# A change to a kernel

A Trainium2 kernel in Tile. Each change is traced through the code before it is run; then its result is given, and at the end why.

## The inputs

From the reference program:

~~~python
D_MODEL = 1024
BATCH = 1
SEQ = 256
DEPTH = 1
HEAD_DIM = 64
BLOCK = 128
DIL_PATTERNS = ((128, 1), (512, 4), (2048, 16))
N_DIL_GROUPS = 3
DIL_HEADS_PER_GROUP = 8
DIL_HEADS = N_DIL_GROUPS * DIL_HEADS_PER_GROUP
DIL_WIDTH = DIL_HEADS * HEAD_DIM
DIL_MERGED = DIL_HEADS_PER_GROUP * HEAD_DIM
SWA_WINDOW = 128
SWA_Q_HEADS = 16
SWA_KV_HEADS = 2
SWA_Q_WIDTH = SWA_Q_HEADS * HEAD_DIM
SWA_KV_WIDTH = SWA_KV_HEADS * HEAD_DIM
IN_WIDTHS = (DIL_WIDTH, DIL_WIDTH, DIL_WIDTH, SWA_Q_WIDTH, SWA_KV_WIDTH, SWA_KV_WIDTH, D_MODEL, D_MODEL)
IN_WIDTH = sum(IN_WIDTHS)
MOE_GROUPS = 4
EXPERTS_PER_GROUP = 8
N_EXPERTS = MOE_GROUPS * EXPERTS_PER_GROUP
TOP_K = 2
D_EXPERT = 512
RMS_EPS = 1e-6
kernel_name = 'hybrid_dilated_swa_sink_hiermoe_block'
_drawn_inputs = setup_inputs
def setup_inputs(seed: int = 0) -> dict:
    key = jax.random.key(seed)
    ks = jax.random.split(key, 20)
    f32 = jnp.float32
    def nrm(k, shape, fan_in):
        return jax.random.normal(k, shape, f32) * (fan_in ** -0.5)
    return {
        'x': jax.random.normal(ks[0], (BATCH, SEQ, D_MODEL), f32),
        'g_mix': 1.0 + 0.05 * jax.random.normal(ks[1], (DEPTH, D_MODEL), f32),
        'w_in': nrm(ks[2], (DEPTH, D_MODEL, IN_WIDTH), D_MODEL),
        'sinks': jax.random.normal(ks[3], (DEPTH, SWA_Q_HEADS), f32),
        'w_br_dil': nrm(ks[4], (DEPTH, DIL_MERGED, D_MODEL), DIL_MERGED),
        'w_br_swa': nrm(ks[5], (DEPTH, SWA_Q_WIDTH, D_MODEL), SWA_Q_WIDTH),
        'w_out': nrm(ks[6], (DEPTH, D_MODEL, D_MODEL), D_MODEL),
        'g_ffn': 1.0 + 0.05 * jax.random.normal(ks[7], (DEPTH, D_MODEL), f32),
        'w_group': nrm(ks[8], (DEPTH, D_MODEL, MOE_GROUPS), D_MODEL),
        'b_group': 0.01 * jax.random.normal(ks[9], (DEPTH, MOE_GROUPS), f32),
        'w_router': nrm(ks[10], (DEPTH, D_MODEL, N_EXPERTS), D_MODEL),
        'b_router': 0.01 * jax.random.normal(ks[11], (DEPTH, N_EXPERTS), f32),
        'w_e_gate': nrm(ks[12], (DEPTH, N_EXPERTS, D_MODEL, D_EXPERT), D_MODEL),
        'w_e_up': nrm(ks[13], (DEPTH, N_EXPERTS, D_MODEL, D_EXPERT), D_MODEL),
        'w_e_down': nrm(ks[14], (DEPTH, N_EXPERTS, D_EXPERT, D_MODEL), D_EXPERT),
        'g_final': 1.0 + 0.05 * jax.random.normal(ks[15], (D_MODEL,), f32),
    }
def setup_inputs(seed=0):
    import zlib
    import numpy as np
    out = dict(_drawn_inputs(seed))
    spreads = {}
    factors = {'b_group': 6.28, 'b_router': 3.94}
    for name, (base, spread) in spreads.items():
        noise = np.random.default_rng([zlib.crc32(name.encode()), seed]).standard_normal(out[name].shape)
        drawn = base * np.exp(spread * noise) if base else spread * noise
        out[name] = __import__('jax').numpy.asarray(drawn.astype(out[name].dtype))
    for name, factor in factors.items():
        out[name] = (out[name] * factor).astype(out[name].dtype)
    return out
~~~

## The kernel

This version passes the check below.

~~~python
from contextlib import ExitStack
import numpy as np
import concourse.bass as bass
import concourse.tile as tile
from concourse import mybir
from concourse._compat import with_exitstack
F32 = mybir.dt.float32
F32R = mybir.dt.float32r
I32 = mybir.dt.int32
U32 = mybir.dt.uint32
AF = mybir.ActivationFunctionType
ALU = mybir.AluOpType
AX = mybir.AxisListType
P = 128
T = 256
D = 1024
NT = T // P
NK = D // P
EPS = 1e-6
NE = 32
NG = 4
HID = 512
CAP = 32
REP = P // CAP
DIL_UNITS = (1, 4, 16)
DIL_BACK = (128, 128, 128)
O_QD, O_KD, O_VD, O_QS, O_KS, O_VS, O_GD, O_GS = 0, 1536, 3072, 4608, 5632, 5760, 5888, 6912
BIG = 1e30
NSLOT = 25
WARM = 6
def _constants():
    p = np.arange(P)[:, None]
    c = np.arange(2 * P)[None, :]
    d0 = p - c[:, :P]
    d1 = p + P - c
    def dist(delta, unit, back, ratio):
        ok = (delta >= 0) & (delta % unit == 0) & (delta <= back * unit)
        return np.where(ok, delta * ratio, BIG)
    ratio = [2.0 ** (-8.0 * g / 3.0) for g in range(3)]
    cols = []
    for h in range(2):
        tok = 4 * (p % 64) + 2 * h + p // 64
        cols.append(dist(tok - (4 * (c % 64) + c // 64), DIL_UNITS[0], DIL_BACK[0], ratio[0]))
        for g in (1, 2):
            cols.append(dist(4 * (p % 64 - c[:, :64]), DIL_UNITS[g], DIL_BACK[g], ratio[g]))
    swa = [dist(d0, 1, 127, 1.0), dist(d1, 1, 127, 1.0)]
    big = np.concatenate(cols, axis=1)
    ident = np.eye(P)
    tri = (p < np.arange(P)[None, :]).astype(np.float64)
    ones = np.ones((P, P))
    count = np.tile(np.arange(1, CAP + 1)[None, :], (P, REP))
    eidx = np.tile(np.arange(NE)[None, :], (P, 1))
    gwt = np.tile(np.array([8.0, 4.0, 2.0, 1.0])[None, :], (P, 1))
    half = np.arange(P) // 64
    qd = np.stack([-0.125 / _sig_dil(2 * a + half) for a in range(4)], axis=1)
    qs = np.stack([-0.125 / _sig_swa(2 * a + half) for a in range(8)], axis=1)
    small = np.concatenate([ident, tri, ones, count, eidx, gwt, qd, qs] + swa, axis=1)
    return small.astype(np.float32), big.astype(np.float32)
def _sig_dil(i):
    return 2.0 ** (-(i + 1) / 3.0)
def _sig_swa(h):
    return 2.0 ** (-(h + 1) / 2.0)
C_ID, C_TRI, C_ONE, C_CNT, C_EIX, C_GWT, C_QD, C_QS, C_SWA = 0, 128, 256, 384, 512, 544, 548, 552, 560
C_SMALL = 944
C_BIG = 768
@with_exitstack
def tile_hybrid_block(
    ctx: ExitStack,
    tc: tile.TileContext,
    x, g_mix, w_in, sinks, w_br_dil, w_br_swa, w_out, g_ffn, w_group, b_group,
    w_router, b_router, w_e_gate, w_e_up, w_e_down, g_final, c_small, c_big, out,
):
    nc = tc.nc
    x, w_in, out = x[0], w_in[0], out[0]
    w_br_dil, w_br_swa, w_out = w_br_dil[0], w_br_swa[0], w_out[0]
    w_group, w_router = w_group[0], w_router[0]
    w_e_gate, w_e_up, w_e_down = w_e_gate[0], w_e_up[0], w_e_down[0]
    sb = ctx.enter_context(tc.tile_pool(name="sb", bufs=1))
    ps = ctx.enter_context(tc.tile_pool(name="ps", bufs=1, space=bass.MemoryType.PSUM))
    V, A, PE, SP = nc.vector, nc.scalar, nc.tensor, nc.sync
    def slot(i, shape, name, dt=F32):
        return sb.tile(shape, dt, tag=f"s{i}", name=name)
    quad = [ps.tile([P, 512], F32, tag=f"quad{g}", name=f"quad{g}") for g in range(4)]
    def bank(tag, shape, name):
        return ps.tile(shape, F32, tag=tag, name=name)
    def by_class(ap):
        return ap.rearrange("p (c j) -> p c j", c=4)
    def in_order(ap):
        return ap.rearrange("p (j c) -> p c j", c=4)
    x_rows = x.rearrange("(j c) d -> c j d", c=4)
    out_rows = out.rearrange("(j c) d -> c j d", c=4)
    def mm(o, lhsT, rhs, start, stop):
        return PE.matmul(o, lhsT, rhs, start=start, stop=stop, skip_group_check=True)
    xt = slot(0, [P, NT, D], "xt")
    cs = sb.tile([P, C_SMALL], F32, tag="cs", name="cs")
    ident = cs[:, C_ID:C_ID + P]
    grow = sb.tile([8, P], F32, tag="ct1", name="grow")
    frow = sb.tile([4, 2 * P], F32, tag="ct0", name="frow")
    SP.dma_start(xt[:, 0, :], x_rows[0:2])
    A.dma_start(ident, c_small[:, C_ID:C_ID + P])
    SP.dma_start(xt[:, 1, :], x_rows[2:4])
    A.dma_start(grow, g_mix[0].rearrange("(k p) -> k p", p=P))
    warm = sb.tile([P, 2], F32, tag="warm", name="warm")
    nc.gpsimd.memset(warm[:, 0:1], 1.0)
    nc.gpsimd.memset(warm[:, 1:2], EPS)
    eps = warm[:, 1:2]
    wout = sb.tile([P, 1], F32, tag="wout", name="wout")
    A.activation(wout, warm[:, 0:1], AF.Sqrt)
    spin = slot(24, [P, T], "spin")
    V.memset(spin[:, 0:T], 0.0)
    spun = bank("V", [P, 512], "spun")
    for _ in range(WARM):
        mm(spun[:, 0:T], spin[:, 0:P], spin[:, 0:T], True, True)
    class Stream:
        def __init__(self, items):
            self.items, self.tiles, self.n, self.free = items, {}, 0, [16, 17, 18, 19]
        def load(self):
            if self.n >= len(self.items):
                return
            src, k0, nk, c0, ncol = self.items[self.n]
            s = self.free.pop(0)
            t = slot(s, [P, 4, 512], f"w{self.n}")
            step = 2 if self.n == 0 else nk
            for j in range(0, nk, step):
                SP.dma_start(
                    t[:, j:j + step, :ncol],
                    src[(k0 + j) * P:(k0 + j + step) * P, c0:c0 + ncol].rearrange("(k p) c -> p k c", p=P),
                )
            self.tiles[self.n] = (t, s)
            self.n += 1
    units = []
    items = []
    def unit(src, nk, c0, ncol, kind, arg=None):
        first = len(items)
        for k0 in range(0, nk, 4):
            items.append((src, k0, min(4, nk - k0), c0, ncol))
        units.append(dict(first=first, nk=nk, ncol=ncol, kind=kind, arg=arg))
    for g in (1, 2, 0):
        unit(w_in, 8, O_QD + 512 * g, 512, "qd", g)
        unit(w_in, 8, O_KD + 512 * g, 512, "kd", g)
        unit(w_in, 8, O_VD + 512 * g, 512, "vd", g)
    unit(w_in, 8, O_KS, 256, "kvs")
    for j in range(2):
        unit(w_in, 8, O_QS + 512 * j, 512, "qs", j)
    for j in range(2):
        unit(w_in, 8, O_GD + 512 * j, 512, "gd", j)
    for j in range(2):
        unit(w_in, 8, O_GS + 512 * j, 512, "gs", j)
    for j in range(2):
        unit(w_br_dil, 4, 512 * j, 512, "brd", j)
    for j in range(2):
        unit(w_br_swa, 8, 512 * j, 512, "brs", j)
    for j in range(2):
        unit(w_out, 8, 512 * j, 512, "out", j)
    stream = Stream(items)
    for _ in range(4):
        stream.load()
    SP.dma_start(cs[:, P:], c_small[:, P:])
    SP.dma_start(frow, g_ffn[0].rearrange("(k c) -> k c", c=2 * P))
    cb = slot(9, [P, C_BIG], "cb")
    SP.dma_start(cb, c_big)
    sink = sb.tile([P, 16], F32, tag="sink", name="sink")
    SP.dma_start(sink, sinks[0:1, :].to_broadcast([P, 16]))
    wr = sb.tile([P, 4, 2, NG + NE], F32, tag="wr", name="wr")
    with nc.allow_non_contiguous_dma(reason="router weights: rows of 16 and 128 bytes, once"):
        for k2 in range(4):
            SP.dma_start(
                wr[:, k2, :, 0:NG], w_group[k2 * 256:(k2 + 1) * 256, :].rearrange("(p r) c -> p r c", r=2))
            SP.dma_start(
                wr[:, k2, :, NG:], w_router[k2 * 256:(k2 + 1) * 256, :].rearrange("(p r) c -> p r c", r=2))
    rb = sb.tile([P, NG + NE], F32, tag="rb", name="rb")
    SP.dma_start(rb[:, 0:NG], b_group[0:1, :].to_broadcast([P, NG]))
    SP.dma_start(rb[:, NG:], b_router[0:1, :].to_broadcast([P, NE]))
    conv_next = [0, 0]
    wtiles = {}
    wslot = {}
    def convert(order=lambda i: i):
        u, kp = conv_next
        if u >= len(units):
            return
        un = units[u]
        n, half = un["first"] + kp // 2, kp % 2
        while stream.n <= n:
            stream.load()
        raw, s = stream.tiles[n]
        nk = 2
        ncol = un["ncol"]
        w = slot(12 + convert.count % 4, [P, 2, 2, 512], f"wh{u}_{kp}", F32R)
        wslot[(u, kp)] = 12 + convert.count % 4
        convert.count += 1
        r = raw[:, 2 * half:2 * half + nk, :ncol]
        order(A.copy(w[:, 0, :, :ncol], r))
        order(V.tensor_tensor(
            out=w[:, 1, :, :ncol], in0=r, in1=w[:, 0, :, :ncol].bitcast(F32), op=ALU.subtract))
        wtiles[(u, kp)] = w
        last = kp == un["nk"] // 2 - 1
        if half == 1 or last:
            if stream.n < len(items):
                stream.free.append(s)
                stream.load()
            else:
                release(s)
        conv_next[:] = [u + 1, 0] if last else [u, kp + 1]
    convert.count = 0
    small = {}
    def sm(name, shape, dt=F32):
        return sb.tile(shape, dt, tag=name, name=name)
    def rstd_of(dst, ssq):
        A.activation(dst, ssq, AF.Sqrt, scale=1.0 / D, bias=eps)
        V.reciprocal(dst, dst)
    ht = slot(1, [P, NT, D], "ht")
    ssq = sm("ssq", [P, 2, 2])
    rs0 = sm("rs0", [P, 2])
    diag = sb.tile([P, 1024], F32, tag="PT", name="diag")
    hT_hi = slot(2, [P, NK, T], "hT_hi", F32R)
    hT_lo = slot(3, [P, NK, T], "hT_lo", F32R)
    pin = tc.keep_in_program_order
    gcol = sm("gcol", [P, 8])
    fcol = sm("fcol", [P, 4, 2])
    for t in range(NT):
        pin(A.activation(ht[:, t, 0:512], xt[:, t, 0:512], AF.Square, accum_out=ssq[:, t, 0:1]))
        pin(V.tensor_tensor_reduce(out=ht[:, t, 512:D], in0=xt[:, t, 512:D], in1=xt[:, t, 512:D], scale=1.0,
                                   scalar=0.0, op0=ALU.mult, op1=ALU.add, accum_out=ssq[:, t, 1:2]))
        if t == 1:
            gps = bank("A1", [P, 512], "gps")
            PE.transpose(gps[:, 0:8], grow, ident[0:8, 0:8])
            pin(V.tensor_copy(gcol, gps[:, 0:8]))
        pin(V.tensor_tensor(out=ssq[:, t, 0:1], in0=ssq[:, t, 0:1], in1=ssq[:, t, 1:2], op=ALU.add))
        rstd_of(rs0[:, t:t + 1], ssq[:, t, 0:1])
        pin(V.tensor_scalar(diag[:, t * P:(t + 1) * P], ident, rs0[:, t:t + 1], None, op0=ALU.mult))
    hps = [bank(b, [P, 512], f"hps{b}")[:, 0:T] for b in ("T", "V", "A0")] + [quad[k][:, 0:T] for k in range(4)]
    def turn(k):
        for t in range(NT):
            mm(hps[k][:, t * P:(t + 1) * P], xt[:, t, k * P:(k + 1) * P], diag[:, t * P:(t + 1) * P], True, True)
    for k in range(7):
        turn(k)
    for kq in range(4):
        convert(pin)
        for k in (2 * kq, 2 * kq + 1):
            pin(A.activation(hT_hi[:, k, :], hps[k], AF.Copy, scale=gcol[:, k:k + 1]))
            pin(V.scalar_tensor_tensor(
                out=hT_lo[:, k, :], in0=hps[k], scalar=gcol[:, k:k + 1],
                in1=hT_hi[:, k, :].bitcast(F32), op0=ALU.mult, op1=ALU.subtract))
            if k == 0:
                hps.append(bank("T", [P, 512], "hps7")[:, 0:T])
                turn(7)
    fps = bank("T", [P, 512], "fps")
    for r in range(2):
        PE.transpose(fps[:, 4 * r:4 + 4 * r], frow[:, r::2], ident[0:4, 0:4])
    V.tensor_copy(fcol.rearrange("p k r -> p r k"), fps[:, 0:8].rearrange("p (r k) -> p r k", r=2))
    qa = slot(4, [P, 2, 4, T], "qa", F32R)
    ka = slot(22, [P, 2, 4, T], "ka", F32R)
    kal = slot(21, [P, 4, T], "kal", F32R)
    qk = [None] + [slot(4 + g, [P, 2, 4, T], f"qk{g}") for g in (1, 2)]
    vd = [slot(7 + t, [P, 3, 512], f"v{t}") for t in range(NT)]
    kx = sb.tile([P, 2, T], F32R, tag="yh", name="kx")
    kxl = sb.tile([P, 2, T], F32R, tag="kxl", name="kxl")
    vst = sb.tile([P, 2, P], F32, tag="yl", name="vs")
    vs = [vst[:, t, :] for t in range(NT)]
    qs = [slot((10, 1)[b], [P, 8, T], f"qs{b}", F32R) for b in range(2)]
    yd = slot(11, [P, 2, 4, T], "yd", F32R)
    late = {}
    bankn = [0]
    def acc():
        bankn[0] ^= 1
        return bank(f"A{bankn[0]}", [P, 512], f"acc{acc.n}")
    acc.n = 0
    def three(o, a_hi, a_lo, b_hi, b_lo, start, stop):
        mm(o, a_hi, b_hi, start, False)
        mm(o, a_lo, b_hi, False, False)
        mm(o, a_hi, b_lo, False, stop)
    freed = []
    flip = [0]
    def copy_any(dst, src):
        flip[0] ^= 1
        if flip[0]:
            V.tensor_copy(dst, src)
        else:
            A.copy(dst, src)
    def evac(un, half, o):
        kind, arg = un["kind"], un["arg"]
        ov = o.rearrange("p (c t) -> p c t", c=2)
        if kind in ("gd", "gs"):
            c = 4 * arg + 2 * half
            copy_any(late[kind][:, c:c + 2, :], ov)
        elif kind == "kvs":
            vT = sb.tile([P, T], F32, tag="ct0", name="vT")
            for j in range(2):
                own = slice(64 * j, 64 * j + 64)
                for b in (j, 1 - j):
                    r = slice(64 * b, 64 * b + 64)
                    A.copy(in_order(kx[r, j, :]), by_class(ov[own, 0, :]))
                for b in range(2):
                    r = slice(64 * b, 64 * b + 64)
                    V.tensor_tensor(out=in_order(kxl[r, j, :]), in0=by_class(ov[own, 0, :]),
                                    in1=in_order(kx[own, j, :].bitcast(F32)), op=ALU.subtract)
            V.tensor_copy(in_order(vT), by_class(ov[:, 1, :]))
            tp = bank("T", [P, 512], "vsT")
            for t in range(NT):
                PE.transpose(tp[:, t * P:(t + 1) * P], vT[:, t * P:(t + 1) * P], ident)
            for t in range(NT):
                V.tensor_copy(vs[t], tp[:, t * P:(t + 1) * P])
        elif kind in ("qs", "qd"):
            for cc in range(2):
                c = 2 * half + cc
                src = ov[:, cc, :]
                if kind == "qd" and arg:
                    V.tensor_scalar(qk[arg][:, 0, c, :], src, cs[:, C_QD + c:C_QD + c + 1], None, op0=ALU.mult)
                    continue
                for b in range(2):
                    own, other = slice(64 * b, 64 * b + 64), slice(64 - 64 * b, 128 - 64 * b)
                    if kind == "qs":
                        j = C_QS + 4 * arg + c
                        hi, lo = (in_order(qs[b][r, 4 * arg + c, :]) for r in (own, other))
                        sv = by_class(src[own])
                    else:
                        j = C_QD + c
                        hi, lo = (qa[r, b, c, :] for r in (own, other))
                        sv = src[own]
                    A.activation(hi, sv, AF.Copy, scale=cs[own, j:j + 1])
                    V.scalar_tensor_tensor(out=lo, in0=sv, scalar=cs[own, j:j + 1], in1=hi.bitcast(F32),
                                           op0=ALU.mult, op1=ALU.subtract)
        elif kind == "kd" and arg == 0:
            c = slice(2 * half, 2 * half + 2)
            for b in range(2):
                own = slice(64 * b, 64 * b + 64)
                for r in (own, slice(64 - 64 * b, 128 - 64 * b)):
                    A.copy(ka[r, b, c, :], ov[own])
                V.tensor_tensor(out=kal[own, c, :], in0=ov[own], in1=ka[own, b, c, :].bitcast(F32), op=ALU.subtract)
        elif kind == "kd":
            A.copy(qk[arg][:, 1, 2 * half:2 * half + 2, :], ov)
        elif kind == "vd" and arg == 0:
            A.copy(vd[half][:, 0, :], o)
        elif kind == "vd":
            rows = slice(64 * (arg - 1), 64 * arg)
            A.copy(vd[half][rows, 1, :], o[0:64, :])
            V.tensor_copy(vd[half][rows, 2, :], o[64:128, :])
        elif kind == "brd":
            c = 4 * arg + 2 * half
            g = late["gd"][:, c:c + 2, :]
            V.tensor_tensor(out=g, in0=g, in1=ov, op=ALU.mult)
        elif kind == "brs":
            c = 4 * arg + 2 * half
            g = late["gs"][:, c:c + 2, :]
            V.tensor_tensor(out=g, in0=g, in1=ov, op=ALU.mult)
            V.tensor_tensor(out=g, in0=g, in1=late["gd"][:, c:c + 2, :], op=ALU.add)
            m_hi, m_lo = late["m_hi"], late["m_lo"]
            A.copy(m_hi[:, c:c + 2, :], g)
            V.tensor_tensor(out=m_lo[:, c:c + 2, :], in0=g, in1=m_hi[:, c:c + 2, :].bitcast(F32), op=ALU.subtract)
        elif kind == "out":
            for k in range(2):
                part = late["x"][:, half, 512 * arg + 256 * k:512 * arg + 256 * k + 256]
                V.tensor_tensor(out=part, in0=part, in1=o[:, 256 * k:256 * k + 256], op=ALU.add)
    def unit_steps(u):
        un = units[u]
        nkp = un["nk"] // 2
        kind = un["kind"]
        npass = 1 if kind == "kvs" else 2
        for half in range(npass):
            acc.n += 1
            o = acc()
            for kp in range(nkp):
                while (u, kp) not in wtiles:
                    convert()
                w = wtiles[(u, kp)]
                if kind in ("vd", "out"):
                    if kind == "vd":
                        a_hi, a_lo = hT_hi, hT_lo
                    else:
                        a_hi, a_lo = late["m_hi"], late["m_lo"]
                    for kk in range(2):
                        k = 2 * kp + kk
                        tt = slice(half * P, half * P + P)
                        three(o, a_hi[:, k, tt], a_lo[:, k, tt], w[:, 0, kk, :], w[:, 1, kk, :],
                              k == 0, k == un["nk"] - 1)
                else:
                    if kind == "brs":
                        b_hi, b_lo = late["ys_hi"], late["ys_lo"]
                    elif kind == "brd":
                        b_hi, b_lo = yd[:, 0], yd[:, 1]
                    else:
                        b_hi, b_lo = hT_hi, hT_lo
                    for cc in range(2):
                        c = 2 * half + cc if npass == 2 else cc
                        for kk in range(2):
                            k = 2 * kp + kk
                            three(o[:, cc * T:(cc + 1) * T], w[:, 0, kk, c * P:(c + 1) * P],
                                  w[:, 1, kk, c * P:(c + 1) * P], b_hi[:, k, :], b_lo[:, k, :],
                                  k == 0 and cc == 0, k == un["nk"] - 1)
                if half == npass - 1:
                    del wtiles[(u, kp)]
                    if conv_next[0] < len(units):
                        convert()
                    else:
                        freed.append(wslot[(u, kp)])
                if kp == nkp - 1:
                    evac(un, half, o)
                yield
    def softmax(pt_, parts, sinkcols=None):
        n = len(parts)
        nm = sb.tile([P, 4], F32, tag=f"nm{softmax.n % 2}", name=f"nm{softmax.n}")
        den = sb.tile([P, 4], F32, tag=f"den{softmax.n % 2}", name=f"den{softmax.n}")
        softmax.n += 1
        views = []
        c0 = 0
        for i, (s, dist, scale, init) in enumerate(parts):
            w = s.shape[-1]
            v = pt_[:, c0:c0 + w]
            c0 += w
            V.tensor_tensor_reduce(out=v, in0=s, in1=dist, scale=float(scale), scalar=init,
                                   op0=ALU.add, op1=ALU.min, accum_out=nm[:, i:i + 1])
            A.activation(v, v, AF.Exp, bias=nm[:, i:i + 1], scale=-1.0, accum_out=den[:, i:i + 1])
            views.append(v)
        if sinkcols is not None:
            es = sb.tile([P, 4], F32, tag="es", name=f"es{softmax.n}")
            V.tensor_tensor(out=es.rearrange("p (h q) -> p h q", h=2),
                            in0=nm.rearrange("p (h q) -> p h q", h=2),
                            in1=sinkcols.unsqueeze(2).to_broadcast([P, 2, 2]), op=ALU.add)
            A.activation(es, es, AF.Exp)
            V.tensor_tensor(out=den, in0=den, in1=es, op=ALU.add)
        V.reciprocal(den[:, 0:n], den[:, 0:n])
        for i, v in enumerate(views):
            V.tensor_scalar(v, v, den[:, i:i + 1], None, op0=ALU.mult)
    softmax.n = 0
    pps = slot(24, [P, 2, 768], "pps")
    nsink = sm("nsink", [P, 16])
    V.tensor_scalar(nsink, sink, -1.0, None, op0=ALU.mult)
    def swa_pair(a):
        kv = a // 4
        sc = quad[2 * (a % 2):2 * (a % 2) + 2]
        for b in range(2):
            r = slice(64 * b, 64 * b + 64)
            for t in range(NT):
                q, o = qs[b][:, a, t * P:(t + 1) * P], sc[b][:, T * t:T * t + T]
                mm(o, q, kx[:, kv, :], True, False)
                mm(o, q[r], kxl[r, kv, :], False, True)
        pp = pps[:, a % 2, :]
        parts = []
        for b in range(2):
            h = 2 * a + b
            parts.append((sc[b][:, 0:P], cs[:, C_SWA:C_SWA + P], _sig_swa(h), nsink[:, h:h + 1]))
            parts.append((sc[b][:, T:2 * T], cs[:, C_SWA + P:C_SWA + P + T], _sig_swa(h), nsink[:, h:h + 1]))
        softmax(pp, parts, sink[:, 2 * a:2 * a + 2])
        yield
        pT = sb.tile([P, 768], F32, tag=("PT", "s23")[a % 2], name=f"spT{a}")
        for b in range(2):
            tp = bank("T", [P, 512], f"stp{a}_{b}")
            for j in range(3):
                PE.transpose(tp[:, j * P:(j + 1) * P], pp[:, 384 * b + j * P:384 * b + (j + 1) * P], ident)
            copy_any(pT[:, 384 * b:384 * b + 384], tp[:, 0:384])
            yield
        o = bank("V", [P, 512], f"spv{a}")
        for b in range(2):
            r = slice(64 * b, 64 * b + 64)
            mm(o[r, 0:T], vs[0][:, 64 * kv:64 * kv + 64], pT[:, 384 * b:384 * b + T], True, False)
        for b in range(2):
            r = slice(64 * b, 64 * b + 64)
            mm(o[r, P:T], vs[1][:, 64 * kv:64 * kv + 64], pT[:, 384 * b + T:384 * b + 384], False, True)
        ys_hi, ys_lo = late["ys_hi"], late["ys_lo"]
        hi, lo, on = by_class(ys_hi[:, a, :]), by_class(ys_lo[:, a, :]), in_order(o[:, 0:T])
        A.copy(hi, on)
        V.tensor_tensor(out=lo, in0=on, in1=hi.bitcast(F32), op=ALU.subtract)
        yield
    def dil_slot(i):
        a, b = i // 2, i % 2
        r = slice(64 * b, 64 * b + 64)
        sc = quad[2 * (i % 2):2 * (i % 2) + 2]
        for h in range(2):
            q = qa[:, b, a, h * P:(h + 1) * P]
            mm(sc[h][:, 0:T], q, ka[:, b, a, :], True, False)
            mm(sc[h][:, 0:T], q[r], kal[r, a, :], False, True)
            for g in (1, 2):
                for cc in range(2):
                    cl = slice(P * h + 64 * cc, P * h + 64 * cc + 64)
                    mm(sc[h][64 * cc:64 * cc + 64, 192 + 64 * g:256 + 64 * g], qk[g][r, 0, a, cl], qk[g][r, 1, a, cl],
                       True, True)
        pp = pps[:, i % 2, :]
        softmax(pp, [(sc[h][:, 0:384], cb[:, 384 * h:384 * h + 384], _sig_dil(i), BIG) for h in range(2)])
        yield
        pT = sb.tile([P, 768], F32, tag=("PT", "s23")[i % 2], name=f"dpT{i}")
        for j in range(3):
            tp = bank("T", [P, 512], f"dtp{i}_{j}")
            for h in range(2):
                PE.transpose(tp[:, h * P:(h + 1) * P], pp[:, 384 * h + j * P:384 * h + (j + 1) * P], ident)
            copy_any(pT[:, T * j:T * j + T], tp[:, 0:T])
            yield
        if b == 0:
            late["dpv"] = bank("V", [P, 512], f"dpv{a}")
        o = late["dpv"]
        hc = slice(64 * i, 64 * i + 64)
        for t in range(NT):
            mm(o[r, 0:T], vd[t][:, 0, hc], pT[:, T * t:T * t + T], t == 0, False)
        for c in range(4):
            mm(o[r, 64 * c:64 * c + 64], vd[c // 2][:, 1 + c % 2, hc], pT[:, 2 * T + 64 * c:2 * T + 64 * c + 64],
               False, c == 3)
        if b == 1:
            A.copy(yd[:, 0, a, :], o[:, 0:T])
            V.tensor_tensor(out=yd[:, 1, a, :], in0=o[:, 0:T], in1=yd[:, 0, a, :].bitcast(F32), op=ALU.subtract)
        yield
    def pipelined(gens, parts):
        gens = list(gens)
        n = len(gens)
        for i in range(n + 2):
            if i < n:
                next(gens[i])
                yield
            mid = gens[i - 1] if 0 < i <= n else None
            if mid:
                next(mid)
                yield
            if i >= 2:
                for _ in gens[i - 2]:
                    yield
            if mid:
                for _ in range(parts - 1):
                    next(mid)
                    yield
    def interleave(main, side, ratio):
        credit = 0.0
        live = True
        for _ in main:
            credit += ratio
            while live and credit >= 1.0:
                credit -= 1.0
                live = next(side, "end") != "end"
        while live:
            live = next(side, "end") != "end"
    def steps_of(kinds):
        for u, un in enumerate(units):
            if un["kind"] in kinds:
                yield from unit_steps(u)
    chunk_items = []
    for e in range(NE):
        for k2 in range(4):
            chunk_items.append((e, 0, k2))
        for h in range(2):
            chunk_items.append((e, 1, h))
    ring = [20]
    chunks = {}
    nchunk = [0]
    def fill(t, e, what, i):
        if what == 0:
            for j, src in enumerate((w_e_gate, w_e_up)):
                SP.dma_start(
                    t[:, j * 1024:(j + 1) * 1024],
                    src[e, 256 * i:256 * (i + 1), :].rearrange("(p r) c -> p (r c)", r=2))
        else:
            parts = 2 if (e, i) == (NE - 1, 1) else 1
            rows = 256 // parts
            for j in range(parts):
                SP.dma_start(
                    t[:, 2048 // parts * j:2048 // parts * (j + 1)].rearrange("p (c o) -> p c o", o=D),
                    w_e_down[e, 256 * i + rows * j:256 * i + rows * (j + 1), :].rearrange("(c p) o -> p c o", p=P))
    def next_slot(name):
        nchunk[0] += 1
        return slot(ring[(nchunk[0] - 1) % len(ring)], [P, 2048], name)
    def release(*slots):
        for s in slots:
            ring.append(s)
            prefetch(1)
    def prefetch(n):
        for _ in range(n):
            m = nchunk[0]
            if m >= len(chunk_items):
                return
            e, what, i = chunk_items[m]
            t = next_slot(f"ew{m}")
            fill(t, e, what, i)
            chunks[(e, what, i)] = t
    rs2 = sm("rs2", [P, 2])
    ss2 = sm("ss2", [P, 2, 4])
    gate = sm("gate", [P, NT, NE])
    asg = sm("asg", [P, NT, NE])
    pos = sm("pos", [P, NT, NE])
    rt = {}
    def route_half(t, hh):
        x2 = late["x2"]
        if hh == 0 and t == 0:
            x2T = slot(6, [P, NT, D], "x2T")
            for i in range(NT):
                rt["x2T", i] = x2T[:, i, :]
        if hh == 0:
            rt["junk", t] = sb.tile([P, T], F32, tag=("yl", "kxl")[t], name=f"junk{t}")
        x2T, junk = rt["x2T", t], rt["junk", t]
        for k in range(2):
            tp = bank(("T", "V")[k], [P, 512], f"xtp{t}_{hh}_{k}")
            A.activation(junk[:, 0:256], late["x"][:, t, 512 * hh + 256 * k:512 * hh + 256 * k + 256], AF.Square,
                         accum_out=ss2[:, t, 2 * hh + k:2 * hh + k + 1])
            for r in range(2):
                PE.transpose(tp[:, r * P:(r + 1) * P], x2[:, t, 2 * hh + k, r, :], ident)
            V.tensor_copy(x2T[:, hh * 512 + 256 * k:hh * 512 + 256 * k + 256], tp[:, 0:256])
    def route_rstd(t):
        V.tensor_reduce(ss2[:, t, 0:1], ss2[:, t, :], axis=AX.X, op=ALU.add)
        rstd_of(rs2[:, t:t + 1], ss2[:, t, 0:1])
    def route_logits(t, hh):
        if hh == 0:
            rt["lp", t] = quad[t]
        lp, x2T = rt["lp", t], rt["x2T", t]
        for kr in range(4 * hh, 4 * hh + 4):
            rt["last"] = mm(lp[:, 0:NG + NE], x2T[:, kr * P:(kr + 1) * P], wr[:, kr // 2, kr % 2, :], kr == 0, kr == 7)
    def route_pick(t):
        lg = sm(f"lg{t}", [P, NG + NE])
        V.scalar_tensor_tensor(out=lg, in0=rt["lp", t][:, 0:NG + NE], scalar=rs2[:, t:t + 1], in1=rb,
                               op0=ALU.mult, op1=ALU.add)
        gm = sm(f"gm{t}", [P, 8])
        oh = sm(f"oh{t}", [P, 8])
        V.tensor_reduce(gm[:, 0:1], lg[:, 0:NG], axis=AX.X, op=ALU.max)
        V.scalar_tensor_tensor(out=oh[:, 0:4], in0=lg[:, 0:NG], scalar=gm[:, 0:1], in1=cs[:, C_GWT:C_GWT + 4],
                               op0=ALU.is_ge, op1=ALU.mult)
        V.tensor_reduce(gm[:, 1:2], oh[:, 0:4], axis=AX.X, op=ALU.max)
        V.tensor_scalar(oh[:, 4:8], oh[:, 0:4], gm[:, 1:2], -BIG, op0=ALU.not_equal, op1=ALU.mult)
        me = sm(f"me{t}", [P, NE])
        V.tensor_tensor(out=me.rearrange("p (g e) -> p g e", g=NG),
                        in0=lg[:, NG:].rearrange("p (g e) -> p g e", g=NG),
                        in1=oh[:, 4:8].unsqueeze(2).to_broadcast([P, NG, 8]), op=ALU.add)
        t8 = sm(f"t8{t}", [P, 8])
        i8 = sm(f"i8{t}", [P, 8], U32)
        f8 = sm(f"f8{t}", [P, 2])
        V.max(t8, me)
        V.max_index(i8, t8, me)
        V.tensor_copy(f8, i8[:, 0:2])
        a1 = sm(f"a1{t}", [P, NE])
        eix = cs[:, C_EIX:C_EIX + NE]
        V.tensor_scalar(a1, eix, f8[:, 0:1], None, op0=ALU.is_equal)
        V.scalar_tensor_tensor(out=asg[:, t, :], in0=eix, scalar=f8[:, 1:2], in1=a1, op0=ALU.is_equal, op1=ALU.add)
        rt["pick", t] = (lg, gm, oh, t8, a1)
    def route_place(t):
        pp_ = bank(f"A{t}", [P, 512], f"pos{t}")
        if t == 0:
            mm(pp_[:, 0:NE], cs[:, C_TRI:C_TRI + P], asg[:, 0, :], True, True)
        else:
            mm(pp_[:, 0:NE], cs[:, C_ONE:C_ONE + P], asg[:, 0, :], True, False)
            mm(pp_[:, 0:NE], cs[:, C_TRI:C_TRI + P], asg[:, 1, :], False, True)
        V.scalar_tensor_tensor(out=pos[:, t, :], in0=pp_[:, 0:NE], scalar=1.0, in1=asg[:, t, :], op0=ALU.add, op1=ALU.mult)
    def route_gates(t):
        lg, gm, oh, t8, a1 = rt["pick", t]
        wv = sm(f"wv{t}", [P, 8])
        V.tensor_scalar(gm[:, 2:3], gm[:, 0:1], -1.0, None, op0=ALU.mult)
        tc.keep_in_program_order(
            A.activation(oh[:, 0:4], lg[:, 0:NG], AF.Exp, bias=gm[:, 2:3], accum_out=wv[:, 0:1]))
        V.tensor_tensor(out=wv[:, 1:2], in0=t8[:, 1:2], in1=t8[:, 0:1], op=ALU.subtract)
        tc.keep_in_program_order(A.activation(wv[:, 2:3], wv[:, 1:2], AF.Exp))
        V.scalar_tensor_tensor(out=wv[:, 3:4], in0=wv[:, 2:3], scalar=1.0, in1=wv[:, 0:1], op0=ALU.add, op1=ALU.mult)
        V.reciprocal(wv[:, 4:5], wv[:, 3:4])
        V.tensor_tensor(out=wv[:, 5:6], in0=wv[:, 4:5], in1=wv[:, 2:3], op=ALU.mult)
        a2 = sm(f"a2{t}", [P, NE])
        V.tensor_tensor(out=a2, in0=asg[:, t, :], in1=a1, op=ALU.subtract)
        V.tensor_scalar(a1, a1, wv[:, 4:5], None, op0=ALU.mult)
        V.scalar_tensor_tensor(out=gate[:, t, :], in0=a2, scalar=wv[:, 5:6], in1=a1, op0=ALU.mult, op1=ALU.add)
    for i, _ in enumerate(steps_of(("qd", "kd", "vd"))):
        if i % 12 == 11 and i > 20 and nchunk[0] < len(ring):
            prefetch(1)
    late["gd"] = slot(0, [P, 8, T], "gd")
    interleave(steps_of(("kvs", "qs", "gd")), pipelined((dil_slot(i) for i in range(8)), 3), 40.0 / 34.0)
    release(7, 8, 9, 21, 22)
    A.activation(late["gd"], late["gd"], AF.Sigmoid)
    late["ys_hi"] = slot(4, [P, 8, T], "ys_hi", F32R)
    late["ys_lo"] = slot(5, [P, 8, T], "ys_lo", F32R)
    late["gs"] = slot(6, [P, 8, T], "gs")
    V.tensor_tensor(out=wr, in0=wr, in1=fcol.unsqueeze(3).to_broadcast([P, 4, 2, NG + NE]), op=ALU.mult)
    interleave(steps_of(("gs", "brd")), pipelined((swa_pair(a) for a in range(8)), 2), 32.0 / 23.0)
    release(2, 3, 10, 1, 24, 11)
    A.activation(late["gs"], late["gs"], AF.Sigmoid)
    A.activation(wout, warm[:, 0:1], AF.Sqrt)
    late["m_hi"] = sb.tile([P, 8, T], F32R, tag="PT", name="m_hi")
    late["m_lo"] = slot(23, [P, 8, T], "m_lo", F32R)
    for _ in steps_of(("brs",)):
        pass
    late["x"] = slot(4, [P, NT, D], "x_again")
    for t in range(NT):
        SP.dma_start(late["x"][:, t, :], x_rows[2 * t:2 * t + 2])
    release(0)
    late["x2"] = x2 = late["x"].rearrange("p t (k c r) -> p t k r c", k=4, r=2)
    outs = steps_of(("out",))
    for i, _ in enumerate(outs):
        release(*freed)
        freed.clear()
        if i == 9:
            route_half(0, 0)
        elif i == 10:
            route_half(1, 0)
        elif i == 12:
            route_half(0, 1)
            route_logits(0, 0)
        elif i == 13:
            route_rstd(0)
            route_logits(0, 1)
        elif i == 14:
            route_pick(0)
    release(*freed, 23)
    route_place(0)
    route_logits(1, 0)
    route_half(1, 1)
    route_rstd(1)
    route_logits(1, 1)
    release(6)
    route_pick(1)
    route_place(1)
    overi = sm("overi", [1, 1], I32)
    gov = sm("gov", [P, NT, NE])
    def count():
        cp = bank("V", [P, 512], "cnt")
        for t in range(NT):
            mm(cp[:, 0:NE], cs[:, C_ONE:C_ONE + P], asg[:, t, :], t == 0, t == NT - 1)
        cmax = sm("cmax", [P, 1])
        over = sm("over", [P, 1])
        V.tensor_reduce(cmax, cp[:, 0:NE], axis=AX.X, op=ALU.max)
        V.tensor_scalar(over, cmax, float(CAP), None, op0=ALU.is_gt)
        V.tensor_copy(overi, over[0:1, :])
        V.scalar_tensor_tensor(out=gov, in0=pos, scalar=float(CAP), in1=gate, op0=ALU.is_gt, op1=ALU.mult)
    wss = slot(5, [P, 2, 768], "wss")
    ws = [wss[:, i, :] for i in range(2)]
    xes = sb.tile([P, 2, D], F32, tag="PT", name="xes")
    yacc = [q.rearrange("p (t c) -> p t c", t=NT) for q in quad]
    xeT = {}
    started = [False]
    def gather(e0):
        q = e0 // REP % 2
        dp = ws[q][:, 0:256].rearrange("p (t s) -> p t s", t=NT)
        xe = xes[:, q, :]
        for t in range(NT):
            if e0 == 0 and t == 0:
                for j in range(REP):
                    nc.gpsimd.tensor_scalar(
                        dp[:, t, CAP * j:CAP * j + CAP], cs[:, C_CNT:C_CNT + CAP], pos[:, t, j:j + 1],
                        rs2[:, t:t + 1], op0=ALU.is_equal, op1=ALU.mult)
                continue
            eq = V.tensor_tensor(
                out=dp[:, t, :].rearrange("p (e s) -> p e s", e=REP),
                in0=cs[:, C_CNT:C_CNT + P].rearrange("p (e s) -> p e s", e=REP),
                in1=pos[:, t, e0:e0 + REP].unsqueeze(2).to_broadcast([P, REP, CAP]), op=ALU.is_equal)
            if e0 <= 2 * REP:
                tc.keep_in_program_order(eq)
            V.tensor_scalar(dp[:, t, :], dp[:, t, :], rs2[:, t:t + 1], None, op0=ALU.mult)
        xeT[e0 // REP] = xe
        for hh in range(2):
            g = bank("TV"[hh] if e0 == 0 else "T", [P, 512], f"ga{e0}_{hh}")
            for t in range(NT):
                for j in range(4):
                    kr = 4 * hh + j
                    mm(g[:, j * P:(j + 1) * P], x2[:, t, kr // 2, kr % 2, :], dp[:, t, :],
                       t == 0 and j == 0, t == NT - 1)
            for j in range(4):
                col = fcol[:, 2 * hh + j // 2, j % 2:j % 2 + 1]
                dst, src = xe[:, hh * 512 + j * P:hh * 512 + (j + 1) * P], g[:, j * P:(j + 1) * P]
                if j % 2:
                    A.activation(dst, src, AF.Copy, scale=col)
                else:
                    V.tensor_scalar(dst, src, col, None, op0=ALU.mult)
            yield
    def scatter_matrix(e):
        dd = ws[e % 2][:, 256:512].rearrange("p (t s) -> p t s", t=NT)
        for t in range(NT):
            eq = V.tensor_scalar(dd[:, t, :], cs[:, C_CNT:C_CNT + P], pos[:, t, e:e + 1], None, op0=ALU.is_equal)
            if e < 2:
                tc.keep_in_program_order(eq)
        cp_ = bank("T", [P, 512], f"ct{e}")
        for t in range(NT):
            PE.transpose(cp_[:, t * P:(t + 1) * P], dd[:, t, :], ident)
        for t in range(NT):
            mm(cp_[:, T:T + 1], dd[:, t, :], gate[:, t, e:e + 1], t == 0, t == NT - 1)
        ct = sb.tile([P, T], F32R, tag=f"ct{e % 2}", name=f"cts{e}")
        gsl = sb.tile([P, 1], F32, tag=f"gsl{e % 2}", name=f"gsl{e}")
        V.tensor_copy(ct, cp_[:, 0:T])
        V.tensor_copy(gsl, cp_[:, T:T + 1])
        return ct, gsl
    def gateup(e):
        gu = bank(f"A{e % 2}", [P, 512], f"gu{e}")
        xe = xeT[e // REP]
        s0 = (e % REP) * CAP
        for k2 in range(4):
            w = chunks[(e, 0, k2)].rearrange("p (u r c) -> p u r c", u=2, r=2)
            for r in range(2):
                kr = 2 * k2 + r
                for j in range(REP):
                    mm(gu[CAP * j:CAP * j + CAP, 0:256], xe[:, kr * P + s0:kr * P + s0 + CAP],
                       w[:, :, r, P * j:P * j + P], kr == 0, kr == 7)
            if k2 == 3:
                ac = ws[e % 2][:, 512:640]
                A.activation(ac, gu[:, 0:P], AF.Silu)
                if e == NE - 1:
                    tc.keep_in_program_order(A.activation(wout, warm[:, 0:1], AF.Sqrt))
                V.tensor_tensor(out=ac, in0=ac, in1=gu[:, P:2 * P], op=ALU.mult)
                acts[e] = ac
            yield
    acts = {}
    def finish(e):
        ac = acts.pop(e)
        tp = bank("T", [P, 512], f"atp{e}")
        PE.transpose(tp[:, 0:P], ac, ident)
        aT = ws[e % 2][:, 640:768]
        V.tensor_copy(aT, tp[:, 0:P])
        yield
        dn = bank("V", [P, 512], f"dn{e}")
        for c in range(4):
            w = chunks[(e, 1, c // 2)].rearrange("p (c o) -> p c o", c=2)
            for g in range(REP):
                mm(dn[CAP * g:CAP * g + CAP, 0:256], aT[:, CAP * c:CAP * c + CAP],
                   w[:, c % 2, 256 * g:256 * g + 256], c == 0, c == 3)
        ct, gsl = cts.pop(e)
        y_hi = sb.tile([P, 256], F32R, tag="yh", name=f"y_hi{e}")
        y_lo = sb.tile([P, 256], F32R, tag="yl", name=f"y_lo{e}")
        A.activation(y_hi, dn[:, 0:256], AF.Copy, scale=gsl)
        V.scalar_tensor_tensor(out=y_lo, in0=dn[:, 0:256], scalar=gsl, in1=y_hi.bitcast(F32),
                               op0=ALU.mult, op1=ALU.subtract)
        yield
        order = [(t, i, g) for t in range(NT) for i in range(2) for g in range(REP)]
        if e == NE - 1:
            order.sort(key=lambda a: (a[2], a[1]))
        for t, i, g in order:
            r = slice(CAP * g, CAP * g + CAP)
            mm(yacc[g][:, t, :], ct[r, t * P:(t + 1) * P], (y_hi, y_lo)[i][r, :], False, e == NE - 1 and i == 1)
        yield
    cts = {}
    def general():
        rv = nc.values_load(overi[0:1, 0:1], min_val=0, max_val=1)
        tl = [chunks[k] for k in sorted(chunks) if k[0] == NE - 1]
        with tc.If(rv > 0):
            h2T, wg, wd0, wd1, misc = tl[0], tl[1], tl[2], tl[3], tl[4]
            dg = misc[:, 0:256]
            aT = misc[:, 256:1280].rearrange("p (j t) -> p j t", j=4)
            ysc = misc[:, 1280:1792]
            gc = misc[:, 1792:1794]
            sgl = misc[:, 1794:2048]
            for t in range(NT):
                V.tensor_scalar(dg[:, t * P:(t + 1) * P], ident, rs2[:, t:t + 1], None, op0=ALU.mult)
            for kr in range(8):
                o = bank("T", [P, 512], f"ov{kr}")
                for t in range(NT):
                    mm(o[:, t * P:(t + 1) * P], x2[:, t, kr // 2, kr % 2, :], dg[:, t * P:(t + 1) * P], True, True)
                V.tensor_scalar(h2T[:, kr * T:(kr + 1) * T], o[:, 0:T], fcol[:, kr // 2, kr % 2:kr % 2 + 1], None,
                                op0=ALU.mult)
            wgv = wg.rearrange("p (u k r c) -> p u k r c", u=2, k=4, r=2)
            with tc.For_i(0, NE, 1) as e:
                for t in range(NT):
                    V.tensor_copy(gc[:, t:t + 1], gov[:, t, bass.ds(e, 1)])
                for i, wd in enumerate((wd0, wd1)):
                    SP.dma_start(
                        wd.rearrange("p (c o) -> p c o", c=2),
                        w_e_down[bass.ds(e, 1), 256 * i:256 * (i + 1), :].rearrange("a (c p) o -> p (a c) o", p=P))
                for j in range(4):
                    for u, src in enumerate((w_e_gate, w_e_up)):
                        for k2 in range(4):
                            SP.dma_start(
                                wgv[:, u, k2],
                                src[bass.ds(e, 1), 256 * k2:256 * (k2 + 1), j * P:(j + 1) * P].rearrange(
                                    "a (p r) c -> p (a r) c", r=2))
                    o = bank("T", [P, 512], f"og{j}")
                    for u in range(2):
                        for kr in range(8):
                            mm(o[:, u * T:(u + 1) * T], wgv[:, u, kr // 2, kr % 2, :], h2T[:, kr * T:(kr + 1) * T],
                               kr == 0, kr == 7)
                    A.activation(aT[:, j, :], o[:, 0:T], AF.Silu)
                    V.tensor_tensor(out=aT[:, j, :], in0=aT[:, j, :], in1=o[:, T:2 * T], op=ALU.mult)
                for t in range(NT):
                    for g in range(2):
                        o = bank("V", [P, 512], f"od{t}{g}")
                        for c in range(4):
                            wd = (wd0, wd1)[c // 2].rearrange("p (c o) -> p c o", c=2)
                            mm(o, aT[:, c, t * P:(t + 1) * P], wd[:, c % 2, 512 * g:512 * g + 512], c == 0, c == 3)
                        V.tensor_scalar(ysc, o, gc[:, t:t + 1], None, op0=ALU.mult)
                        for q in range(2):
                            mm(yacc[2 * g + q][:, t, :], ident, ysc[:, 256 * q:256 * q + 256], False, False)
            A.activation(wout, gc[:, 0:1], AF.Sqrt)
    def run(g, n=1):
        for _ in range(n):
            next(g, None)
    with tc.issue_after(rt["last"].ins):
        for _ in gather(0):
            pass
    for t in range(NT):
        route_gates(t)
    count()
    fin = gat = iter(())
    for e in range(NE):
        if e % REP == 0 and e + REP < NE:
            gat = gather(e + REP)
        gu = gateup(e)
        run(gu)
        run(fin)
        if e == 0:
            for t in range(NT):
                for g in range(REP):
                    mm(yacc[g][:, t, :], ident, late["x"][:, t, 256 * g:256 * g + 256], t == 0, False)
        run(gu, 3)
        prefetch(4)
        fin = finish(e)
        cts[e] = scatter_matrix(e)
        run(fin)
        run(gat)
        run(fin)
        prefetch(2)
        if e == NE - 2:
            gf = next_slot("gf")
            SP.dma_start(gf[:, 0:D], g_final.rearrange("(a d) -> a d", a=1).to_broadcast([P, D]))
    run(fin)
    general()
    zq = next_slot("zq")
    zo = next_slot("zo")
    fs = sm("fs", [P, NT, REP])
    fr = sm("fr", [P, NT])
    zo = zo.rearrange("p (t g c) -> p t g c", t=NT, g=REP)
    gf = gf[:, 0:D].rearrange("p (g c) -> p g c", g=REP)
    for g in range(REP):
        for t in range(NT):
            A.activation(zq[:, 256 * t:256 * t + 256], yacc[g][:, t, :], AF.Square, accum_out=fs[:, t, g:g + 1])
        V.tensor_tensor(out=zo[:, :, g, :], in0=yacc[g], in1=gf[:, g, :].unsqueeze(1).to_broadcast([P, NT, 256]),
                        op=ALU.mult)
    V.tensor_reduce(fr, fs, axis=AX.X, op=ALU.add)
    rstd_of(fr, fr)
    for t in range(NT):
        if t == 0:
            A.activation(zo[:, t], zo[:, t], AF.Copy, scale=fr[:, t:t + 1])
        else:
            V.tensor_scalar(zo[:, t], zo[:, t], fr[:, t:t + 1], None, op0=ALU.mult)
        SP.dma_start(out_rows[2 * t:2 * t + 2], zo[:, t].rearrange("p g c -> p (g c)"))
_INS = ["x", "g_mix", "w_in", "sinks", "w_br_dil", "w_br_swa", "w_out", "g_ffn", "w_group", "b_group",
        "w_router", "b_router", "w_e_gate", "w_e_up", "w_e_down", "g_final"]
def kernel(**inputs):
    import concourse.bacc as bacc
    from concourse.bass_utils import run_bass_kernel_spmd
    nc = bacc.Bacc("TRN2", target_bir_lowering=False, num_devices=1, dynamic_dma_scratch_size=512)
    arrays, args = {}, []
    def given(name, a):
        a = np.ascontiguousarray(a)
        arrays[name] = a
        args.append(nc.dram_tensor(name, a.shape, mybir.dt.from_np(a.dtype), kind="ExternalInput").ap())
    for name in _INS:
        given(f"in_{name}_dram", inputs[name])
    small, big = _constants()
    given("c_small_dram", small)
    given("c_big_dram", big)
    args.append(nc.dram_tensor("out_0_dram", inputs["x"].shape, F32, kind="ExternalOutput").ap())
    with tile.TileContext(nc) as tc:
        tile_hybrid_block(tc, *args)
    r = run_bass_kernel_spmd(nc, [arrays], core_ids=[0])
    return r.results[0]["out_0_dram"]
~~~

## The check

Each version is built for the chip and then run in the instruction-level simulator with its race detector on. The run must end, and the outputs must be finite and agree with the reference within bounds. A version can fail by a data race, a semaphore race, a deadlock, NaN or inf, wrong values, a read of memory that it has not written, or a refusal by the build. The simulator fills memory that was never written with NaN and refuses most reads of bytes that still belong to an earlier tile. Tile gives a tile its slot at its first write; tiles of one tag take their slots in the order in which the code first writes them, while other ready work may be reordered; a deadlock over slots is found when the kernel is built.

## Change 1, to the kernel above

~~~diff
--- before.py
+++ after.py
@@ -551,9 +551,10 @@
                 SP.dma_start(
                     t[:, 2048 // parts * j:2048 // parts * (j + 1)].rearrange("p (c o) -> p c o", o=D),
                     w_e_down[e, 256 * i + rows * j:256 * i + rows * (j + 1), :].rearrange("(c p) o -> p c o", p=P))
+    turnn = [0]
     def next_slot(name):
-        nchunk[0] += 1
-        return slot(ring[(nchunk[0] - 1) % len(ring)], [P, 2048], name)
+        turnn[0] += 1
+        return slot(ring[(turnn[0] - 1) % len(ring)], [P, 2048], name)
     def release(*slots):
         for s in slots:
             ring.append(s)
@@ -563,6 +564,7 @@
             m = nchunk[0]
             if m >= len(chunk_items):
                 return
+            nchunk[0] += 1
             e, what, i = chunk_items[m]
             t = next_slot(f"ew{m}")
             fill(t, e, what, i)
@@ -814,7 +816,7 @@
     cts = {}
     def general():
         rv = nc.values_load(overi[0:1, 0:1], min_val=0, max_val=1)
-        tl = [chunks[k] for k in sorted(chunks) if k[0] == NE - 1]
+        tl = [next_slot(f"over{i}") for i in range(5)]
         with tc.If(rv > 0):
             h2T, wg, wd0, wd1, misc = tl[0], tl[1], tl[2], tl[3], tl[4]
             dg = misc[:, 0:256]
@@ -861,7 +863,7 @@
                         V.tensor_scalar(ysc, o, gc[:, t:t + 1], None, op0=ALU.mult)
                         for q in range(2):
                             mm(yacc[2 * g + q][:, t, :], ident, ysc[:, 256 * q:256 * q + 256], False, False)
-            A.activation(wout, gc[:, 0:1], AF.Sqrt)
+            A.activation(wout, gc[:, 0:1], AF.Silu)
     def run(g, n=1):
         for _ in range(n):
             next(g, None)
@@ -873,6 +875,8 @@
     count()
     fin = gat = iter(())
     for e in range(NE):
+        if e == NE // 2:
+            general()
         if e % REP == 0 and e + REP < NE:
             gat = gather(e + REP)
         gu = gateup(e)
@@ -894,7 +898,6 @@
             gf = next_slot("gf")
             SP.dma_start(gf[:, 0:D], g_final.rearrange("(a d) -> a d", a=1).to_broadcast([P, D]))
     run(fin)
-    general()
     zq = next_slot("zq")
     zo = next_slot("zo")
     fs = sm("fs", [P, NT, REP])
~~~

### Trace

1. Hunks in the diff's order.
 - `turnn = [0]` and `next_slot`: the ring index comes from a new counter. It touches the tags `s{ring[...]}`.
 - `prefetch`: `nchunk[0] += 1` now counts chunks only, after the early return.
 - `general`: `tl` becomes five new tiles `over0..over4` from `next_slot`, instead of the chunks of expert 31.
 - `general`: the last activation changes from Sqrt to Silu, reading `gc[:, 0:1]` and writing `wout`.
 - The expert loop calls `general()` at `e == NE // 2`, which is 16.
 - The call after the loop is removed.

2. Counters before the loop. In `prefetch`, `m = nchunk[0]` is read, then `nchunk` goes to m+1, then `next_slot` raises `turnn`. With no other caller of `next_slot`, both counters move together, so chunk m uses `ring[m % len(ring)]` once the ring is full. While the ring grows, each `release` appends one slot and prefetches once, so the index is that of the new slot. This matches the old code.

3. Ring size. Start: [20], with one `prefetch(1)` in the first step loop, because `nchunk[0] < len(ring)` holds only once. Then `release(7, 8, 9, 21, 22)` adds 5, `release(2, 3, 10, 1, 24, 11)` adds 6 and `release(0)` adds 1. The end of the weight stream adds slots 16 to 19, the `freed` list adds 12 to 15, and 23 and 6 come last. The sum is 1+5+6+1+4+4+1+1 = 23. At the expert loop `nchunk = turnn = 23`, so chunks 0 to 22 are assigned.

4. Loop trips before 16. Trip 0: after `run(gu, 3)`, `prefetch(4)` takes turns 23 to 26, whose earlier holders are turns 0 to 3, the four gate/up chunks of expert 0. All their matmuls are already written in the code. After the second `run(fin)`, which emits the `dn` matmuls, `prefetch(2)` takes turns 27 and 28, formerly chunks 4 and 5. Trip 15 ends with 23 + 16·6 = 119 turns used. In every trip the refill follows the last read of the earlier holder, so those trips are sound.

5. Trip 16, top. `general()` runs before `gu = gateup(e)`. Its line `tl = [next_slot(f"over{i}") for i in range(5)]` takes turns 119 to 123, ring positions 119 % 23 = 4 to 8. The earlier holders are turns 96 to 100. Chunk 96 is 6·16, so these are expert 16's four gate/up chunks (96 to 99) and its first down chunk (100). Question: are those chunks finished with? No. Their first reads are `w = chunks[(e, 0, k2)]` in `gateup(16)` and `w = chunks[(e, 1, c // 2)]` in `finish(16)`, both emitted later than `general()`.

6. Question: can the later reads be scheduled ahead, so that the slots free in time? Tile may reorder ready work, and a tile gets its slot at its first write.
 - Gate/up: the matmuls of expert 16 write `gu16` in tag A0, which `general` does not use. Their operand `xeT[4]` was gathered in trips 12 and 13 and lies in `xes`. Nothing in these data dependences needs the `If`. If the scheduler can hoist them over the block, chunks 96 to 99 may free. This part is possible, not certain.
 - Down: `misc = tl[4]` sits on the slot of chunk 100. Its first write is `V.tensor_scalar(dg[:, t * P:(t + 1) * P], ident, ...)`, the very first compute in the `If`.

7. Following chunk 100. Its readers are the `dn16` matmuls with c = 0 and 1. These read `aT`, written by `V.tensor_copy(aT, tp[:, 0:P])`, where `tp = bank("T", ..., "atp16")`. Tag T has one buffer (`ps` has `bufs=1`), and tiles of one tag are first written in code order. `general` has already written tiles of that tag inside the `If`: `ov0..ov7` and `og0..og3`. So `atp16` must come after them. The first of them, `ov0`, is written by a matmul reading `dg`, that is, `misc`. `dn16` itself is also in tag V, after the `od{t}{g}` tiles of the `If`.

8. The cycle: `misc` first write waits for release of chunk 100; that release waits for `dn16`; `dn16` waits for `aT`; `aT` waits for `atp16` in bank T; `atp16` waits for `ov0` and the later tiles of bank T; `ov0` waits for `dg` in `misc`. No engine order is needed for this, so reordering cannot break it. That the branch would be untaken at run time does not help, because slots are settled while building.

9. Can another slot serve `misc`? `slot(i, ...)` names the tag `s{i}` in a pool with `bufs=1`, so each tag has a single buffer and the tile cannot move. Could the 23-slot count be wrong and hit a free slot? Each release assigns a chunk at once and each trip refills exactly six, so no ring slot is idle at the top of trip 16: the oldest unread chunk is always the next turn's holder. The finding stands.

10. Remaining places, briefly.
 - Turns after the call: `prefetch(4)` in trip 16 takes turns 124 to 127, formerly chunks 101 to 104, which hold down chunk 1 of expert 16 and three chunks of expert 17. The DMAs would merely wait longer; this adds delay rather than wrong bytes.
 - `overi`, `gov`, `rs2` and `fcol` are written before the loop, by `count()`, routing and the transposes, so the earlier call does not read them unwritten.
 - `yacc` was opened in trip 0 by the `ident` matmuls with `t == 0` as start, so adding with start False in the middle is in accordance with the accumulation rule on the Trainium skill's PSUM page: a matmul without `first_mm` accumulates where the bit is set.
 - `A.activation(wout, gc[:, 0:1], AF.Silu)` follows writes of `gc` in the loop body and is a legal SBUF operand.
 - `gf`, `zq` and `zo` come after the last chunk and take later turns; nothing there reads a name that vanished.

11. Weighing. The slot cycle through `misc`, chunk 100 and bank T holds on every schedule, and it is found when the kernel is built, before any value is computed. The gate/up tiles of expert 16 add a second, weaker version of it. No value fault can be met ahead of that. The expected result is a deadlock reported by the build.

Verdict before the run: it deadlocks (chance of passing: 3 in 100).

### Result

The version deadlocked.

~~~text
DeadlockException: Deadlock detected!
Tile over4_5138 (needed by I-5139, BassTileConditionalBlock from kernel.py::820) is waiting for a slot of tag 's10' of pool 'sb' (bufs=1); all of that tag's slots are held by ew100_4799.
Tile ew119_5382 (needed by I-5383, InstDMACopy from kernel.py::551) is waiting for a slot of tag 's1' of pool 'sb' (bufs=1); all of that tag's slots are held by ew101_4852.
Tile ew124_5448 (needed by I-5449, InstDMACopy from kernel.py::551) is waiting for a slot of tag 's0' of pool 'sb' (bufs=1); all of that tag's slots are held by ew106_4914.
Tile ew125_5501 (needed by I-5502, InstDMACopy from kernel.py::551) is waiting for a slot of tag 's16' of pool 'sb' (bufs=1); all of that tag's slots are held by ew107_4967.
Tile ew130_5563 (needed by I-5564, InstDMACopy from kernel.py::551) is waiting for a slot of tag 's15' of pool 'sb' (bufs=1); all of that tag's slots are held by ew112_5016.
Tile ew131_5616 (needed by I-5617, InstDMACopy from kernel.py::551) is waiting for a slot of tag 's23' of pool 'sb' (bufs=1); all of that tag's slots are held by ew113_5069.
Tile ew136_5665 (needed by I-5666, InstDMACopy from kernel.py::551) is waiting for a slot of tag 's9' of pool 'sb' (bufs=1); all of that tag's slots are held by ew118_5118.
Tile ew143_5820 (needed by I-5821, InstDMACopy from kernel.py::551) is waiting for a slot of tag 's24' of pool 'sb' (bufs=1); all of that tag's slots are held by ew120_5384.
Tile ew144_5822 (needed by I-5823, InstDMACopy from kernel.py::544) is waiting for a slot of tag 's11' of pool 'sb' (bufs=1); all of that tag's slots are held by ew121_5387.
Tile ew151_5944 (needed by I-5945, InstDMACopy from kernel.py::544) is waiting
  line 937, in kernel: with tile.TileContext(nc) as tc:
~~~

## Trying a fix

Steps 5 to 8 found it: over4_5138, the fifth ring tile and so misc, wants s10, held by ew100_4799, expert 16's first down chunk. The five over tiles need slots already read; only trip 16's end, before any refill, offers them, and their turns must then be handed back.

~~~diff
--- before.py
+++ after.py
@@ -818,4 +818,5 @@
         rv = nc.values_load(overi[0:1, 0:1], min_val=0, max_val=1)
         tl = [next_slot(f"over{i}") for i in range(5)]
+        turnn[0] -= len(tl)
         with tc.If(rv > 0):
             h2T, wg, wd0, wd1, misc = tl[0], tl[1], tl[2], tl[3], tl[4]
@@ -876,6 +877,4 @@
     fin = gat = iter(())
     for e in range(NE):
-        if e == NE // 2:
-            general()
         if e % REP == 0 and e + REP < NE:
             gat = gather(e + REP)
@@ -888,5 +887,6 @@
                     mm(yacc[g][:, t, :], ident, late["x"][:, t, 256 * g:256 * g + 256], t == 0, False)
         run(gu, 3)
-        prefetch(4)
+        if e != NE // 2:
+            prefetch(4)
         fin = finish(e)
         cts[e] = scatter_matrix(e)
@@ -894,4 +894,7 @@
         run(gat)
         run(fin)
+        if e == NE // 2:
+            general()
+            prefetch(4)
         prefetch(2)
         if e == NE - 2:
~~~

At the end of trip 16 the readers of chunks 96 to 101 are all emitted, so positions 4 to 8 can free before the block. Taking five turns back lets chunks 119 to 123 follow the over tiles and chunk 124 follow chunk 101, so every later refill again follows a read chunk. The remaining risk is the block itself in mid-loop: its first writes to ring tiles inside the branch, and its adds into the open yacc groups. Both look sound. Chance of passing: 85 in 100.

The patched version passed the check.

The run confirms that the slot cycle is gone and that nothing else fails the check; the patched version was not run on a chip. The patch cures the fault for the check. "Only trip 16's end" is false: the end of trip 15, with that trip's refills held back, also offers read slots. Nor is it shown that the five turns "must" be handed back: without that the next refills would take slots five turns further on and wait for later reads, which by itself closes no cycle. Given up: the call at the top of trip 16, and the early `prefetch(4)` of that trip, which is now written after the block. No run tested a hunk alone.

## Why change 1 failed

Tiles of one tag are first written in code order, by the check's text, and with one buffer each waits for the earlier tile's release. A block may therefore not need a slot whose holder is read only through a bank that the block fills first. Before the change `general()` ran after the loop, on chunks of expert 31 that had already been read, so it asked for no new ring slot.

On a chip. The build stops while the instructions are being ordered, so no program exists and nothing reaches a chip.

The trace in hindsight. The forecast of a deadlock was right. Steps 5, 7 and 8 decided it and hold; the message bears out the ring count of step 3.

Step 6 left open whether chunks 96 to 99 could free. They likely did free; among the `over` tiles the printed part of the message lists only `over4`, and the second, weaker cycle that step 11 named did not show there. The delayed refills that step 10 saw were not run to an end: the patched version takes the five turns back, so that shift is absent there.

To carry over. When a block of scratch tiles is moved into the middle of a loop that prefetches through a slot ring, compute which chunk holds each slot at that point, and check that the holder's last read is written before the block or, if it is written after, needs nothing that waits for the block, such as a single-buffer bank that the block fills first.
